# Final attention stage: scheduling of head 2's normalisation and of the first output-weight splits

A Trainium2 kernel in Tile, reviewed for correctness before it was run.

## The reference

~~~python
import math
import jax, jax.numpy as jnp
from jax import lax
import numpy as np
D_MODEL = 1024
BATCH = 1
SEQ = 1024
DEPTH = 1
MEM_LEN = 256
N_MLSTM_HEADS = 4
MLSTM_HEAD_DIM = 128
MLSTM_WIDTH = N_MLSTM_HEADS * MLSTM_HEAD_DIM
CONV_WIDTH = 4
MLSTM_CHUNK = 128
N_DIFF_HEADS = 4
DIFF_QK_DIM = 64
DIFF_V_DIM = 2 * DIFF_QK_DIM
DIFF_WIDTH = N_DIFF_HEADS * DIFF_V_DIM
Q_BLOCK = 128
N_MEM_HEADS = 4
MEM_HEAD_DIM = 128
MEM_WIDTH = N_MEM_HEADS * MEM_HEAD_DIM
MIX_WIDTH = MLSTM_WIDTH + DIFF_WIDTH + MEM_WIDTH
IN_WIDTHS = (MLSTM_WIDTH, MLSTM_WIDTH, MLSTM_WIDTH,
             2 * N_DIFF_HEADS * DIFF_QK_DIM, 2 * N_DIFF_HEADS * DIFF_QK_DIM, DIFF_WIDTH, DIFF_WIDTH,
             MEM_WIDTH, MEM_WIDTH)
IN_WIDTH = 4608
NORM_EPS = 1e-6
kernel_name = 'hybrid_mlstm_diffattn_memxattn'
def _split_cols(a, widths):
    offs = np.cumsum(widths)[:-1].tolist()
    return jnp.split(a, offs, axis=-1)
def rmsnorm(x, g):
    xf = x.astype(jnp.float32)
    y = xf * lax.rsqrt(jnp.mean(xf * xf, axis=-1, keepdims=True) + NORM_EPS)
    return (y * g.astype(jnp.float32)).astype(x.dtype)
def head_layernorm(h, g):
    mu = jnp.mean(h, axis=-1, keepdims=True)
    var = jnp.mean(jnp.square(h - mu), axis=-1, keepdims=True)
    y = (h - mu) * lax.rsqrt(var + NORM_EPS)
    y = y.reshape(h.shape[0], h.shape[1], -1)
    return y * g.astype(jnp.float32)
def causal_depthwise_conv(x, w, b):
    y = lax.conv_general_dilated(x, w[:, None, :], window_strides=(1,),
                                 padding=[(CONV_WIDTH - 1, 0)],
                                 dimension_numbers=('NWC', 'WIO', 'NWC'),
                                 feature_group_count=x.shape[-1])
    return y + b
def mlstm_chunkwise(q, k, v, i_pre, f_pre):
    B_, H_, S_, dh = q.shape
    L = MLSTM_CHUNK
    nc = S_ // L
    k = k * (dh ** -0.5)
    log_f = jax.nn.log_sigmoid(f_pre)
    def chunks(a):
        a = a.reshape((B_, H_, nc, L) + a.shape[3:])
        return jnp.moveaxis(a, 2, 0)
    qc, kc, vc, ic = chunks(q), chunks(k), chunks(v), chunks(i_pre)
    bc = jnp.cumsum(chunks(log_f), axis=-1)
    tri = jnp.tril(jnp.ones((L, L), dtype=bool))
    def step(carry, inp):
        C, n, m = carry
        qb, kb, vb, ib, bb = inp
        d = bb[..., :, None] - bb[..., None, :] + ib[..., None, :]
        d = jnp.where(tri, d, -jnp.inf)
        g = bb + m[..., None]
        m_t = jnp.maximum(g, jnp.max(d, axis=-1))
        s_qk = jnp.einsum('bhtk,bhsk->bhts', qb, kb) * jnp.exp(d - m_t[..., None])
        inter = jnp.exp(g - m_t)
        num = (jnp.einsum('bhts,bhsv->bhtv', s_qk, vb)
               + inter[..., None] * jnp.einsum('bhvk,bhtk->bhtv', C, qb))
        den = jnp.sum(s_qk, axis=-1) + inter * jnp.einsum('bhk,bhtk->bht', n, qb)
        h = num / jnp.maximum(jnp.abs(den), jnp.exp(-m_t))[..., None]
        b_end = bb[..., -1]
        a = b_end[..., None] - bb + ib
        m_new = jnp.maximum(b_end + m, jnp.max(a, axis=-1))
        wa = jnp.exp(a - m_new[..., None])
        decay = jnp.exp(b_end + m - m_new)
        C_new = decay[..., None, None] * C + jnp.einsum('bhs,bhsv,bhsk->bhvk', wa, vb, kb)
        n_new = decay[..., None] * n + jnp.einsum('bhs,bhsk->bhk', wa, kb)
        return (C_new, n_new, m_new), h
    init = (jnp.zeros((B_, H_, dh, dh), jnp.float32),
            jnp.zeros((B_, H_, dh), jnp.float32),
            jnp.zeros((B_, H_), jnp.float32))
    _, h = lax.scan(step, init, (qc, kc, vc, ic, bc))
    return jnp.moveaxis(h, 0, 2).reshape(B_, H_, S_, dh)
def diff_causal_attention(q, k, v, lam):
    S_ = q.shape[3]
    scale = DIFF_QK_DIM ** -0.5
    outs = []
    for j in range(S_ // Q_BLOCK):
        lo, hi = j * Q_BLOCK, (j + 1) * Q_BLOCK
        s = jnp.einsum('bhmqd,bhmkd->bhmqk', q[:, :, :, lo:hi], k[:, :, :, :hi]).astype(jnp.float32) * scale
        mask = jnp.arange(hi)[None, :] <= jnp.arange(lo, hi)[:, None]
        p = jax.nn.softmax(jnp.where(mask, s, -jnp.inf), axis=-1)
        pd = p[:, :, 0] - lam * p[:, :, 1]
        outs.append(jnp.einsum('bhqk,bhkd->bhqd', pd.astype(v.dtype), v[:, :, :hi]))
    return jnp.concatenate(outs, axis=2)
def setup_inputs(seed: int = 0) -> dict:
    key = jax.random.key(seed)
    ks = jax.random.split(key, 24)
    nrm = jax.random.normal
    f32 = jnp.float32
    H = N_MLSTM_HEADS
    b_i = 0.1 * nrm(ks[10], (DEPTH, H), f32)
    b_f = 3.0 + 3.0 * jax.random.uniform(ks[11], (DEPTH, H), f32)
    return {
        'x': nrm(ks[0], (BATCH, SEQ, D_MODEL), f32),
        'mem': nrm(ks[1], (BATCH, MEM_LEN, D_MODEL), f32),
        'norm_g': 1.0 + 0.02 * nrm(ks[2], (DEPTH, D_MODEL), f32),
        'w_in': nrm(ks[3], (DEPTH, D_MODEL, IN_WIDTH), f32) * D_MODEL ** -0.5,
        'conv_w': nrm(ks[4], (DEPTH, CONV_WIDTH, MLSTM_WIDTH), f32) * CONV_WIDTH ** -0.5,
        'conv_b': 0.01 * nrm(ks[5], (DEPTH, MLSTM_WIDTH), f32),
        'wq_m': nrm(ks[6], (DEPTH, H, MLSTM_HEAD_DIM, MLSTM_HEAD_DIM), f32) * MLSTM_HEAD_DIM ** -0.5,
        'wk_m': nrm(ks[7], (DEPTH, H, MLSTM_HEAD_DIM, MLSTM_HEAD_DIM), f32) * MLSTM_HEAD_DIM ** -0.5,
        'wv_m': nrm(ks[8], (DEPTH, H, MLSTM_HEAD_DIM, MLSTM_HEAD_DIM), f32) * MLSTM_HEAD_DIM ** -0.5,
        'w_if': nrm(ks[9], (DEPTH, 3 * MLSTM_WIDTH, 2 * H), f32) * (3 * MLSTM_WIDTH) ** -0.5,
        'b_if': jnp.concatenate([b_i, b_f], axis=-1),
        'mnorm_g': 1.0 + 0.02 * nrm(ks[12], (DEPTH, MLSTM_WIDTH), f32),
        'skip_m': 1.0 + 0.02 * nrm(ks[13], (DEPTH, MLSTM_WIDTH), f32),
        'lam_q1': 0.1 * nrm(ks[14], (DEPTH, DIFF_QK_DIM), f32),
        'lam_k1': 0.1 * nrm(ks[15], (DEPTH, DIFF_QK_DIM), f32),
        'lam_q2': 0.1 * nrm(ks[16], (DEPTH, DIFF_QK_DIM), f32),
        'lam_k2': 0.1 * nrm(ks[17], (DEPTH, DIFF_QK_DIM), f32),
        'dnorm_g': 1.0 + 0.02 * nrm(ks[18], (DEPTH, DIFF_WIDTH), f32),
        'mem_norm_g': 1.0 + 0.02 * nrm(ks[19], (DEPTH, D_MODEL), f32),
        'w_mem_kv': nrm(ks[20], (DEPTH, D_MODEL, 2 * MEM_WIDTH), f32) * D_MODEL ** -0.5,
        'w_out': nrm(ks[21], (DEPTH, MIX_WIDTH, D_MODEL), f32) * MIX_WIDTH ** -0.5,
        'final_g': 1.0 + 0.02 * nrm(ks[22], (D_MODEL,), f32),
    }
def reference(x, mem, norm_g, w_in, conv_w, conv_b, wq_m, wk_m, wv_m, w_if, b_if, mnorm_g, skip_m,
              lam_q1, lam_k1, lam_q2, lam_k2, dnorm_g, mem_norm_g, w_mem_kv, w_out, final_g):
    B_, S_, _ = x.shape
    Hm, dh = N_MLSTM_HEADS, MLSTM_HEAD_DIM
    Hd, Hc = N_DIFF_HEADS, N_MEM_HEADS
    for l in range(DEPTH):
        h = rmsnorm(x, norm_g[l])
        proj = h @ w_in[l]
        x_m, o_m, z_m, q_d, k_d, v_d, z_d, q_c, z_c = _split_cols(proj, IN_WIDTHS)
        x_cv = jax.nn.silu(causal_depthwise_conv(x_m, conv_w[l], conv_b[l]))
        xch = x_cv.reshape(B_, S_, Hm, dh)
        xmh = x_m.reshape(B_, S_, Hm, dh)
        q = jnp.einsum('bshd,hde->bshe', xch, wq_m[l])
        k = jnp.einsum('bshd,hde->bshe', xch, wk_m[l])
        v = jnp.einsum('bshd,hde->bshe', xmh, wv_m[l])
        qkv = jnp.concatenate([q, k, v], axis=2).reshape(B_, S_, 3 * MLSTM_WIDTH)
        gates = (qkv @ w_if[l] + b_if[l]).astype(jnp.float32)
        i_pre = jnp.transpose(gates[..., :Hm], (0, 2, 1))
        f_pre = jnp.transpose(gates[..., Hm:], (0, 2, 1))
        tr = lambda a: jnp.transpose(a.astype(jnp.float32), (0, 2, 1, 3))
        h_t = mlstm_chunkwise(tr(q), tr(k), tr(v), i_pre, f_pre)
        h_t = jnp.transpose(h_t, (0, 2, 1, 3))
        h_t = jax.nn.sigmoid(o_m.reshape(B_, S_, Hm, dh).astype(jnp.float32)) * h_t
        y_m = head_layernorm(h_t, mnorm_g[l]).astype(x.dtype)
        y_m = (y_m + skip_m[l] * x_cv) * jax.nn.silu(z_m)
        qd = jnp.transpose(q_d.reshape(B_, S_, Hd, 2, DIFF_QK_DIM), (0, 2, 3, 1, 4))
        kd = jnp.transpose(k_d.reshape(B_, S_, Hd, 2, DIFF_QK_DIM), (0, 2, 3, 1, 4))
        vd = jnp.transpose(v_d.reshape(B_, S_, Hd, DIFF_V_DIM), (0, 2, 1, 3))
        lam_init = 0.8 - 0.6 * math.exp(-0.3 * l)
        lam = (jnp.exp(jnp.sum(lam_q1[l].astype(jnp.float32) * lam_k1[l].astype(jnp.float32)))
               - jnp.exp(jnp.sum(lam_q2[l].astype(jnp.float32) * lam_k2[l].astype(jnp.float32)))
               + lam_init)
        od = jnp.transpose(diff_causal_attention(qd, kd, vd, lam), (0, 2, 1, 3))
        od = rmsnorm(od, dnorm_g[l].reshape(Hd, DIFF_V_DIM)) * (1.0 - lam_init)
        y_d = od.reshape(B_, S_, DIFF_WIDTH) * jax.nn.silu(z_d)
        kv = rmsnorm(mem, mem_norm_g[l]) @ w_mem_kv[l]
        km = kv[..., :MEM_WIDTH].reshape(B_, -1, Hc, MEM_HEAD_DIM)
        vm = kv[..., MEM_WIDTH:].reshape(B_, -1, Hc, MEM_HEAD_DIM)
        qc = q_c.reshape(B_, S_, Hc, MEM_HEAD_DIM)
        sc = jnp.einsum('bshd,bmhd->bhsm', qc, km).astype(jnp.float32) * MEM_HEAD_DIM ** -0.5
        pc = jax.nn.softmax(sc, axis=-1).astype(x.dtype)
        oc = jnp.einsum('bhsm,bmhd->bshd', pc, vm).reshape(B_, S_, MEM_WIDTH)
        y_c = oc * jax.nn.silu(z_c)
        y = jnp.concatenate([y_m, y_d, y_c], axis=-1) @ w_out[l]
        x = x + y
    return rmsnorm(x, final_g)
_first_inputs = setup_inputs
def setup_inputs(seed=0):
    import zlib
    import numpy as np
    out = dict(_first_inputs(seed))
    spreads = {}
    factors = {'norm_g': 3.08,
     'conv_b': 8.0,
     'mnorm_g': 200.0,
     'skip_m': 143.629,
     'lam_q1': 200.0,
     'dnorm_g': 200.0,
     'mem_norm_g': 59.701,
     'final_g': 22.327}
    for name, (base, spread) in spreads.items():
        noise = np.random.default_rng([zlib.crc32(name.encode()), seed]).standard_normal(out[name].shape)
        drawn = base * np.exp(spread * noise) if base else spread * noise
        out[name] = __import__('jax').numpy.asarray(drawn.astype(out[name].dtype))
    for name, factor in factors.items():
        out[name] = (out[name] * factor).astype(out[name].dtype)
    return out
_narrow_inputs = setup_inputs
def setup_inputs(seed=0):
    out = dict(_narrow_inputs(seed))
    wider = {'mnorm_g': 6.53, 'skip_m': 4.46, 'dnorm_g': 8.35, 'final_g': 3.16}
    for name, times in wider.items():
        mean = out[name].mean()
        out[name] = (mean + times * (out[name] - mean)).astype(out[name].dtype)
    return out
_drawn_inputs = setup_inputs
def setup_inputs(seed=0):
    import zlib
    import numpy as np
    out = dict(_drawn_inputs(seed))
    spreads = {}
    factors = {}
    for name, (base, spread) in spreads.items():
        noise = np.random.default_rng([zlib.crc32(name.encode()), seed]).standard_normal(out[name].shape)
        drawn = base * np.exp(spread * noise) if base else spread * noise
        out[name] = __import__('jax').numpy.asarray(drawn.astype(out[name].dtype))
    for name, factor in factors.items():
        out[name] = (out[name] * factor).astype(out[name].dtype)
    return out
~~~

## The kernel before

This version passed the check below.

Parts that the change does not touch are left out, as marked.

~~~python
from contextlib import ExitStack
import concourse.bass as bass
import concourse.tile as tile
from concourse import mybir
from concourse.masks import make_identity
from concourse._compat import with_exitstack
F32 = mybir.dt.float32
F32R = mybir.dt.float32r
BF16 = mybir.dt.bfloat16
AF = mybir.ActivationFunctionType
ALU = mybir.AluOpType
AX = mybir.AxisListType
P = 128
S = 1024
D = 1024
NB = 8
H = 4
EPS = 1e-6
NEG = -1.0e30
LAM_INIT = 0.2
CS = float(P) ** -0.5
POOL_LO = ("wkm0", "wkm1")
BUFS = {"h": 16, "w": 8, "g": 5, "qk": 14, "vd": 4, "p": 4, "pT": 2}
WIDE = ("qk",)
C_XM, C_OM, C_ZM, C_QD, C_KD, C_VD, C_ZD, C_QC, C_ZC = [512 * i for i in range(9)]
@with_exitstack
def hybrid_layer(ctx: ExitStack, tc: tile.TileContext, x, mem, norm_g, w_in, conv_w, conv_b, wq_m, wk_m,
# ... lines 28 to 34 left out
    cst = ctx.enter_context(tc.tile_pool(name="cst", bufs=1))
    sm = ctx.enter_context(tc.tile_pool(name="sm", bufs=3))
    ps = ctx.enter_context(tc.tile_pool(name="ps", bufs=2, space=bass.MemoryType.PSUM))
    dr = ctx.enter_context(tc.tile_pool(name="dr", bufs=1, space=bass.MemoryType.DRAM))
    big = ctx.enter_context(tc.tile_pool(name="big", bufs=1))
    def slot(tag, name, dt=F32, n=1024):
        tile_ = big.tile([P, max(n, 1032) if tag in WIDE else n], dt, tag=tag, bufs=BUFS[tag], name=name)
# ... lines 42 to 44 left out
    def pj(name):
        return ps.tile([P, 512], F32, tag="pj", name=name)
    def po(name):
        return ps.tile([P, 512], F32, tag="o", name=name)
    def pbig(name):
        return ps.tile([P, 1024], F32, tag="s", name=name)
    act.preload_act_table_set("natural_log_exp_and_others")
    ident = cst.tile([P, P], F32, name="ident")
    make_identity(nc, ident)
    identb = cst.tile([P, P], BF16, name="identb")
    dve.tensor_copy(out=identb, in_=ident)
    maskb = cst.tile([P, P], BF16, name="maskb")
# ... lines 57 to 59 left out
    mhalf = cst.tile([P, 8], F32, name="mhalf")
    dve.memset(mhalf, -0.5)
    def rsqrt_mean(dst, ssq, n, width, tag):
        t = sm.tile([P, 8], F32, tag="rs", name=f"rs_{tag}")
# ... lines 64 to 141 left out
    Y = dr.tile([NB, P, 12, P], F32, name="Yd")
# ... lines 143 to 145 left out
    def norm_transpose(src, blocks, g_, tag, sink):
        gbc, gsrc = g_
        for b in blocks:
# ... lines 149 to 153 left out
            ssq = sm.tile([P, 1], F32, tag="ssq", name=f"{tag}ssq{b}")
            act.activation(xn, xt, AF.Square, accum_out=ssq)
            rstd = sm.tile([P, 1], F32, tag="rstd", name=f"{tag}rstd{b}")
# ... lines 157 to 201 left out
    wcomb = cst.tile([P, 64], F32, name="wcomb")
# ... lines 203 to 246 left out
    def cross_core(h, t):
# ... lines 248 to 253 left out
        nb = sm.tile([P, 4], F32, tag="cnb", name=f"cnb{h}{t}")
# ... lines 255 to 257 left out
        sums = sm.tile([P, 4], F32, tag="csum", name=f"csum{h}{t}")
# ... lines 259 to 302 left out
    mn = cst.tile([P, H], F32, name="mn")
    sk = cst.tile([P, H], F32, name="sk")
    cb = cst.tile([P, H], F32, name="cb")
    cw = cst.tile([P, 4, H], F32, name="cw")
    bif = cst.tile([P, 8], F32, name="bif")
# ... lines 308 to 313 left out
    dnc = cst.tile([P, H], F32, name="dnc")
# ... lines 315 to 320 left out
    nlam = cst.tile([P, 1], F32, name="nlam")
    lt = lamt[:, 256:384].rearrange("p (i e) -> p i e", i=2)
    ls = cst.tile([P, 2], F32, name="ls")
# ... lines 324 to 346 left out
    DW = ["wqd0", "wkd0", "wqd1", "wkd1", "wzd0", "wqd2", "wkd2", "wzd1", "wqd3", "wkd3", "wzd2", "wzd3"]
# ... lines 348 to 383 left out
    def scores(h, j, m):
        if h not in od_:
            od_[h] = slot("qk", f"od{h}", n=1032)[:, :1024].rearrange("p (b c) -> p b c", b=NB)
            ssq_[h] = sm.tile([P, NB], F32, tag="dssq", name=f"dssq{h}")
        n = (j + 1) * P
        if m == 0:
            bk[h, j] = [sm.tile([P, 2], F32, tag=tg, name=f"{tg}{h}{j}") for tg in ("dnb", "dsum")] + [[]]
# ... lines 391 to 404 left out
        if m:
            rec = sm.tile([P, 3], F32, tag="drec", name=f"drec{h}{j}")
# ... lines 407 to 425 left out
    def values(h, j):
# ... lines 427 to 432 left out
        sq = sm.tile([P, P], F32, tag="dsq", name=f"dsq{h}{j}", bufs=2)
        act.activation(sq, acc, AF.Square, scale=rec[:, 0:1], accum_out=ssq[:, j:j + 1])
    def diff_norm(h, ts):
        od = od_[h]
        b0, b1 = 4 * ts[0], 4 * ts[-1] + 4
        rstd = sm.tile([P, NB], F32, tag="drstd", name=f"drstd{h}{b0}")
# ... lines 439 to 459 left out
    SOd = [dr.tile([P, 512], F32, name=f"SOd{b}") for b in range(NB)]
# ... lines 461 to 474 left out
    SG = half("SG").rearrange("p (b k c) -> p b k c", b=NB, k=8)
# ... lines 476 to 482 left out
    QKd = dr.tile([NB, P, 2, H, P], F32, name="QKd")
    KVd = dr.tile([NB, P, 1032], F32, name="KVd")
    SZd = [dr.tile([4, P, 512], F32, name=f"SZd{t}") for t in range(2)]
# ... lines 486 to 530 left out
    RBd = dr.tile([NB, 2, H, P], F32, name="RBd")
    DCd = dr.tile([H, NB], F32, name="DCd")
    dec = cst.tile([P, H, NB], F32, name="dec")
    colA = cst.tile([P, NB, H], F32, name="colA")
    colW = cst.tile([P, NB, H], F32, name="colW")
    colE = cst.tile([P, NB, H], F32, name="colE")
    def gates():
        G = cst.tile([P, NB, 8], F32, name="G")
        dve.tensor_reduce(out=G, in_=SG.rearrange("p b k c -> p b c k"), op=ALU.add, axis=AX.X)
        dve.tensor_tensor(out=G, in0=G, in1=bif.unsqueeze(1).broadcast_to([P, NB, 8]), op=ALU.add)
        LF = cst.tile([P, NB, H], F32, name="LF")
        L2 = cst.tile([P, NB, H], F32, name="L2")
# ... lines 543 to 566 left out
        mp = cst.tile([H, NB], F32, name="mp")
# ... lines 568 to 574 left out
        decr = cst.tile([H, NB], F32, name="decr")
# ... lines 576 to 646 left out
    def chunk_b(c):
# ... lines 648 to 669 left out
        r = sm.tile([P, 2, 2], F32, tag="mr", name=f"mr{c}")
# ... lines 671 to 673 left out
        dve.tensor_tensor(out=r4, in0=r4, in1=colE[:, c, :], op=ALU.max)
        dve.reciprocal(out=r4, in_=r4)
        u = t1[:, :512]
        for h in range(H):
            act.activation(hs(u, h), pn[h // 2][:, h % 2, :P], AF.Copy, scale=r4[:, h:h + 1])
    def chunk_out(c):
        t1 = cl_[c][1]
        u, ym = t1[:, :512], t1[:, 512:]
        soz = so_[c]
        dve.tensor_tensor(out=u, in0=u, in1=soz[:, :512], op=ALU.mult)
        mv = sm.tile([P, H, 2], F32, tag="mv", name=f"mv{c}")
        st = sm.tile([P, H, 6], F32, tag="bst", name=f"bst{c}")
        for h in range(H):
            dve.bn_stats(out=st[:, h, :], in_=hs(u, h))
        for h in range(H):
            dve.bn_aggr(out=mv[:, h, :], in_=st[:, h, :])
        rst = sm.tile([P, H], F32, tag="mrs", name=f"mrs{c}")
        dve.tensor_scalar(out=rst, in0=mv[:, :, 1], scalar1=EPS, scalar2=None, op0=ALU.add)
        pool.tensor_tensor(out=rst, in0=rst, in1=mhalf[:, :H], op=ALU.pow)
        for h in range(H):
            dve.tensor_scalar(out=hs(u, h), in0=hs(u, h), scalar1=mv[:, h, 0:1], scalar2=rst[:, h:h + 1], op0=ALU.subtract,
                              op1=ALU.mult)
        pt = po(f"mt{c}")
        for h in range(H):
            pe.transpose(out=hs(pt, h), in_=hs(u, h), identity=ident)
        for h in range(H):
            dve.scalar_tensor_tensor(out=hs(ym, h), in0=hs(pt, h), scalar=mn[:, h:h + 1], in1=hs(ym, h),
                                     op0=ALU.mult, op1=ALU.add)
        dve.tensor_tensor(out=ym, in0=ym, in1=soz[:, 512:], op=ALU.mult)
        store(out=Y[c, :, 0:4, :], in_=ym.rearrange("p (h s) -> p h s", h=H))
    wo, wor_ = {}, {}
    KORD = (4, 5, 0, 1, 2, 3)
    CORD = (4, 5, 6, 7, 0, 1, 2, 3)
    WO = [(kp, nh) for kp in KORD for nh in range(2)]
    def fetch_wo(n):
        wov = w_out.rearrange("(k p) c -> p k c", p=P)
        while len(wor_) < min(n, len(WO)):
            kp, nh = WO[len(wor_)]
            raw = wor_[kp, nh] = slot("vd" if len(wor_) % 5 < 3 else "qk", f"wor{kp}{nh}")
            load(out=raw.rearrange("p (k c) -> p k c", k=2),
                 in_=wov[:, 2 * kp:2 * kp + 2, nh * 512:(nh + 1) * 512])
    def split_wo(kps):
        for kp in kps:
            for nh in range(2):
                i = WO.index((kp, nh))
                fetch_wo(i + 5)
                hi, lo = wo[kp, nh] = [slot("w" if kp > 3 else "h", f"wo{kp}{nh}{part}", F32R) for part in range(2)]
                raw = wor_[kp, nh]
                if i < 6 and i % 2 == 0:
                    pool.tensor_scalar(out=hi, in0=raw, scalar1=1.0, scalar2=0.0, op0=ALU.mult, op1=ALU.add)
                else:
                    act.activation(hi, raw, AF.Copy)
                (dve if i in (6, 7) else pool).tensor_tensor(out=lo, in0=raw, in1=hi.bitcast(F32), op=ALU.subtract)
    yp_, yd_, xr_, accs_ = {}, {}, {}, {}
    def y_load(c, rtag="p"):
        yr = slot(rtag, f"yr{c}")
        load(out=yr, in_=Y[c, :, 0:8, :].rearrange("p k s -> p (k s)"))
        yh, yl = yp_[c] = slot("qk", f"yh{c}", F32R), slot("qk", f"yl{c}", F32R)
        split(yh, yl, yr)
    def yd_load(c):
        yr = slot("p", f"ydr{c}")[:, :384]
        load(out=yr, in_=Y[c, :, 8:11, :].rearrange("p k s -> p (k s)"))
        yd = yd_[c] = slot("pT", f"yd{c}", F32R)
        split(yd[:, :384], yd[:, 512:896], yr)
        xr = xr_[c] = slot("qk", f"xr{c}")
        load(out=xr, in_=x[c * P:(c + 1) * P, :])
    def product_steps(c, nh, kps, c0=0, n_=512, acc=None):
        if c == CORD[1] and (c, 0) not in accs_:
            two = pbig(f"op{c}")
            accs_[c, 0], accs_[c, 1] = two[:, :512], two[:, 512:]
        elif (c, nh) not in accs_:
            accs_[c, nh] = pj(f"op{c}{nh}")
        acc = accs_[c, nh] if acc is None else acc
        for kp in kps:
            for k in (2 * kp, 2 * kp + 1):
                if k == 7:
                    yp = [hs(y7[c // 4], c % 4), hs(y7[c // 4], c % 4, 512)]
                elif 4 <= k < 7:
                    yp = [hs(yd_[c], k - 4), hs(yd_[c], k - 4, 512)]
                else:
                    yp = [hs(y_, k if k < 4 else k - 4) for y_ in yp_[c]]
                o = (k % 2) * 512 + c0
                for n, (a_, b_) in enumerate(((0, 0), (0, 1), (1, 0))):
                    pe.matmul(acc[:, c0:c0 + n_], lhsT=yp[a_], rhs=wo[kp, nh][b_][:, o:o + n_],
                              start=k == 2 * KORD[0] and n == 0, stop=k == 2 * KORD[-1] + 1 and n == 2)
                    yield
    def products(*a):
        run(product_steps(*a))
    def out_block(c, kps=KORD):
        xr = xr_[c]
        fs = sm.tile([P, 2], F32, tag="fssq", name=f"fssq{c}")
        fr = sm.tile([P, 1], F32, tag="rstd", name=f"frstd{c}")
        if c == CORD[-1]:
            xg = slot("qk", f"xg{c}")
            fs3 = sm.tile([P, 4], F32, tag="fssq3", name="fssq3", bufs=1)
            last = po("oplast")
            for i, (nh, c0, n_) in enumerate(((0, 0, 512), (1, 0, 256), (1, 256, 256))):
                products(c, nh, KORD, c0, n_, last if i == 2 else None)
                acc = (last if i == 2 else accs_[c, nh])[:, c0:c0 + n_]
                cs = slice(nh * 512 + c0, nh * 512 + c0 + n_)
                dve.tensor_tensor(out=xr[:, cs], in0=acc, in1=xr[:, cs], op=ALU.add)
                act.activation(acc, xr[:, cs], AF.Square, accum_out=fs3[:, i:i + 1])
                dve.tensor_tensor(out=xg[:, cs], in0=xr[:, cs], in1=fg[:, cs], op=ALU.mult)
            dve.tensor_reduce(out=fr, in_=fs3[:, :3], op=ALU.add, axis=AX.X)
            rsqrt_mean(fr, fr, D, 1, f"f{c}")
            act.activation(xr[:, :512], xg[:, :512], AF.Copy, scale=fr)
            store(out=out[c * P:(c + 1) * P, :512], in_=xr[:, :512])
            dve.tensor_scalar(out=xr[:, 512:], in0=xg[:, 512:], scalar1=fr, scalar2=None, op0=ALU.mult)
            nc.scalar.dma_start(out=out[c * P:(c + 1) * P, 512:], in_=xr[:, 512:])
            return
        for nh in range(2):
            products(c, nh, kps)
        for nh in range(2):
            acc = accs_[c, nh]
            cs = slice(nh * 512, (nh + 1) * 512)
            dve.tensor_tensor(out=xr[:, cs], in0=acc, in1=xr[:, cs], op=ALU.add)
            act.activation(acc, xr[:, cs], AF.Square, accum_out=fs[:, nh:nh + 1])
        dve.tensor_tensor(out=fr, in0=fs[:, 0:1], in1=fs[:, 1:2], op=ALU.add)
        rsqrt_mean(fr, fr, D, 1, f"f{c}")
        for nh in range(2):
            cs = slice(nh * 512, (nh + 1) * 512)
            dve.scalar_tensor_tensor(out=xr[:, cs], in0=xr[:, cs], scalar=fr, in1=fg[:, cs], op0=ALU.mult, op1=ALU.mult)
            store(out=out[c * P:(c + 1) * P, cs], in_=xr[:, cs])
    vd = [slot("vd", f"vd{h}").rearrange("p (b c) -> p b c", b=NB) for h in range(H)]
    for h in range(H):
        zm_head(h)
    chunk_load(0)
    chunk_load(1)
    chunk_a(0)
    w2 = None
    for c in range(NB):
        if c + 2 < NB:
            chunk_load(c + 2)
        out_load(c)
        if c + 1 < NB:
            chunk_a(c + 1)
        if c % 4 == 0:
            w2 = load_w256(f"wvd{c // 4}")
        vd_block(c // 4, 2 * (c % 4), w2)
        chunk_b(c)
        vd_block(c // 4, 2 * (c % 4) + 1, w2)
        if c:
            chunk_out(c - 1)
    chunk_out(NB - 1)
    run(proj_steps(0))
    ctx.enter_context(tc.manual_schedule(engines={mybir.EngineType.PE}))
    MM = 0.232
    block_us = lambda j: 2 * (2 * 0.058 * (j + 1) + 0.04) + 0.11 * (j + 1) + 0.224 * (j + 1)
    pend = {"T": None, "V": None}
    todo = []
    def fill(n):
        while n > 0 and todo:
            try:
                next(todo[0])
                n -= 1
            except StopIteration:
                todo.pop(0)
        return n
    def step(blk, n):
        parts = [n // 4 + (i < n % 4) for i in range(4)]
        if blk:
            scores(*blk, 0)
        fill(parts[0])
        if pend["V"]:
            values(*pend["V"])
        fill(parts[1])
        if blk:
            scores(*blk, 1)
        fill(parts[2])
        if pend["T"]:
            turn(*pend["T"])
        fill(parts[3])
        pend["V"], pend["T"] = pend["T"], blk
    def stage(blocks, n_mm, after=None):
        span = n_mm * MM + sum(block_us(j) for _, j in blocks)
        done, used = 0.0, 0
        for i, (h, j) in enumerate(blocks):
            want = max(0, round(((i + 1) * span / len(blocks) - done - block_us(j)) / MM))
            want = min(want, n_mm - used)
            step((h, j), want)
            used += want
            done += want * MM + block_us(j)
            if after:
                after(i)
    def tail(h):
        def f(i):
            if i == 1 and h:
                diff_norm(h - 1, (0, 1))
            if i == 3 and h:
                diff_out(h - 1, (0, 1))
        return f
    JS = (0, 7, 1, 6, 2, 5, 3, 4)
    for h in range(H - 1):
        todo += [proj_steps(h + 1), z_steps(h)]
        stage([(h, j) for j in JS], 144, tail(h))
        fill(1000)
    c0, c1, c2 = CORD[:3]
    y_load(c0, "qk")
    todo.append(z_steps(3))
    def last(i):
        if i == 1:
            diff_norm(2, (0, 1))
            todo.extend(product_steps(c0, nh, KORD[:2]) for nh in range(2))
        if i == 2:
            diff_out(2, (0, 1))
            split_wo(KORD[:2])
        if i == 4:
            split_wo(KORD[2:4])
            todo.extend(product_steps(c0, nh, KORD[2:4]) for nh in range(2))
        if i == 6:
            y_load(c1)
    stage([(3, j) for j in JS], 96, last)
    todo.extend(product_steps(c1, nh, KORD[:4]) for nh in range(2))
    step(None, 12)
    step(None, 12)
    diff_norm(3, (1,))
    split_wo(KORD[4:])
    yd_load(c0)
    fill(24)
    diff_out(3, (1,))
    diff_norm(3, (0,))
    fill(1000)
    yd_load(c1)
    fg = slot("qk", "fg")
    load(out=fg, in_=final_g.partition_broadcast(P))
    for i, c in enumerate(CORD):
        if 0 < i < NB - 1:
            y_load(CORD[i + 1])
            yd_load(CORD[i + 1])
        out_block(c, KORD if i > 1 else KORD[4:])
        if i == 0:
            diff_out(3, (0,))
_INS = ['x', 'mem', 'norm_g', 'w_in', 'conv_w', 'conv_b', 'wq_m', 'wk_m', 'wv_m', 'w_if', 'b_if', 'mnorm_g', 'skip_m',
        'lam_q1', 'lam_k1', 'lam_q2', 'lam_k2', 'dnorm_g', 'mem_norm_g', 'w_mem_kv', 'w_out', 'final_g']
_OUTS = [((1, 1024, 1024), 'float32')]
def kernel(**inputs):
    import numpy as _np
    import concourse.bacc as _bacc
    import concourse.tile as _tile
    from concourse import mybir as _mybir
    from concourse.bass_utils import run_bass_kernel_spmd as _run
    nc = _bacc.Bacc("TRN2", target_bir_lowering=False, num_devices=1)
    arrays, args = {}, []
    for name in _INS:
        a = _np.ascontiguousarray(inputs[name])
        arrays[f"in_{name}_dram"] = a
        args.append(nc.dram_tensor(f"in_{name}_dram", a.shape, _mybir.dt.from_np(a.dtype), kind="ExternalInput").ap())
    for i, (shape, dtype) in enumerate(_OUTS):
        dt = _mybir.dt.from_np(_np.dtype(dtype))
        args.append(nc.dram_tensor(f"out_{i}_dram", shape, dt, kind="ExternalOutput").ap())
    with _tile.TileContext(nc, schedule_with_timeline_sim=True) as tc:
        hybrid_layer(tc, *args)
    r = _run(nc, [arrays], core_ids=[0])
    got = tuple(r.results[0][f"out_{i}_dram"] for i in range(len(_OUTS)))
    return got[0]
~~~

## The change

During head 3's eight attention blocks, filler matmuls keep the tensor engine busy: the last gate projection, then the first output products for row block `c0`. The change brings the first output-weight splits forward from after the third block to after the first, together with head 2's `diff_norm`. The weight parts are then made before the product steps that use them are queued. DMA, Pool and ScalarE also get more time to prepare `wo` for `KORD[:2]`.

~~~diff
--- before.py
+++ after.py
@@ -870,14 +870,14 @@
     c0, c1, c2 = CORD[:3]
     y_load(c0, "qk")
     todo.append(z_steps(3))
     def last(i):
-        if i == 1:
+        if i == 0:
             diff_norm(2, (0, 1))
+            split_wo(KORD[:2])
             todo.extend(product_steps(c0, nh, KORD[:2]) for nh in range(2))
         if i == 2:
             diff_out(2, (0, 1))
-            split_wo(KORD[:2])
         if i == 4:
             split_wo(KORD[2:4])
             todo.extend(product_steps(c0, nh, KORD[2:4]) for nh in range(2))
         if i == 6:
~~~

## The check

The check is the build for the chip, then a run in the instruction-level simulator with its race detector on. The run must end, and the outputs must be finite and agree with the reference within bounds. The ways it can end:

A. it passes
B. a data race: two accesses to the same memory (SBUF, PSUM or DRAM) that nothing orders, a PSUM bank conflict among them
C. a semaphore race: a wait that different increments can meet, or an increment or clear that is not ordered with a wait and can change what the wait sees
D. deadlock or hang: instructions wait on each other for ever, whether the build finds the cycle, the simulator stops, or the run times out
E. NaN or inf turns up in an output or on the way
F. wrong values: finite, but they differ from the reference by more than the check allows
G. a read of memory that was never written or still holds another tile's data, or an access out of bounds
H. the build refuses the kernel: no space, an operand or instruction that the hardware rules do not allow, or a check of the builder such as low-precision accumulation
I. the chip stops the program with an error

## The review, before the run

**Head 2's last block against `diff_norm(2, (0, 1))` (least trusted).** `step` is a two-stage delay line. It runs `values(*pend["V"])`, then `turn(*pend["T"])`, and ends with `pend["V"], pend["T"] = pend["T"], blk`. A block's `values` is therefore emitted two steps after its `scores`.

`JS` ends in 3, 4, so the trace across the stage boundary is:
- End of head 2's stage: V = (2,3), T = (2,4). The `fill(1000)` that follows drains `todo` only and leaves `pend` alone.
- Head 3, i = 0: `values(2,3)`, `turn(2,4)`. Then V = (2,4), T = (3,0).
- `after(0)`: the new code calls `diff_norm(2, (0, 1))`.
- Head 3, i = 1: `values(2,4)` is emitted only here.

In `diff_norm`, `b0, b1 = 4 * ts[0], 4 * ts[-1] + 4` gives 0 to 8, so block 4 is included. Column 4 of head 2's `ssq` is produced by `accum_out=ssq[:, j:j + 1]` in `values(2,4)`. The `od` columns of block 4 are produced in the same call (those lines are left out).

At `after(0)` neither has a writer earlier in the program. Dependency tracking cannot make a read wait for a write traced later; it orders the later write after the read. This is not a race but a read of missing data.

Two other places confirm the two-step lag. `tail` uses `i == 1` for the same job, and the end of the kernel runs `step(None, 12)` twice before `diff_norm(3, (1,))`.

What the read finds:
- `ssq` has tag `dssq` with three slots, and head 2 is the third user. Column 4 is either never written (NaN) or left over from head 0.
- `od` sits in a `qk` slot, a heavily reused tag of 14. Block 4 most likely still belongs to an earlier tile, which the simulator refuses.
- If neither were caught, `values(2,4)` would later put unnormalised data in block 4. `diff_out(2)` would then store rows 512 to 639 wrong but finite.

**`wo` for kp 4 and 5.** Splitting before queueing is safe: every `wo[kp, nh]` exists before a product step reads it. The products still follow `z_steps(3)` in `todo`.

**`w` slots.** The two kps need 2 × 2 × 2 = 8 tiles against `BUFS["w"]` = 8. Some may wait for `z_steps(3)` to release its weights. Those matmuls precede the products on the tensor engine, and no visible line makes them wait for `wo`.

**`vd` slots.** Raw tiles 0, 1 and 2 take `vd` slots. The third may wait for head 2's V, whose last reader is `values(2,4)` at i = 1. That call does not depend on the raw tile, so there is no cycle.

**`qk` slots.** Raw tiles 3 and 4 are now written before `od3`'s first write in `values(3,0)`. Head 3's operands (six), two `od`, three `y` tiles and two raw tiles come to roughly 13 of 14. This looks safe, though the omitted lines prevent an exact count.

**PSUM.** `accs_[c0, nh]` still takes its `pj` tiles after the gate projection. Product order and `start`/`stop` flags are unchanged.

**Filler count.** `block_us` gives 21, 3 and 18 fillers for the first three steps. Products begin only after the gate projection, apparently 48 matmuls, so they start no earlier than before.

**Numerics and semaphores.** No arithmetic changes, and no semaphore is written by hand.

The main doubt is whether the missing data is reported as a bad read or first as NaN.

Chances: A 3%, B 2%, C 1%, D 5%, E 15%, F 11%, G 60%, H 2%, I 1%.

Forecast: G.

## The result

The version read memory that it had not written, or went out of bounds.

~~~text
RuntimeError: Attempt to read data for sbuf tensor dssq2_5370 (id: 567) accessed memory that's partially uninitialized
~~~

## The repair

A later version passed the same check. Against the failing version:

~~~diff
--- before.py
+++ after.py
@@ -866,20 +866,22 @@
     for h in range(H - 1):
         todo += [proj_steps(h + 1), z_steps(h)]
         stage([(h, j) for j in JS], 144, tail(h))
         fill(1000)
     c0, c1, c2 = CORD[:3]
     y_load(c0, "qk")
     todo.append(z_steps(3))
     def last(i):
         if i == 0:
+            split_wo(KORD[:1])
+        if i == 1:
             diff_norm(2, (0, 1))
-            split_wo(KORD[:2])
+            split_wo(KORD[1:2])
             todo.extend(product_steps(c0, nh, KORD[:2]) for nh in range(2))
         if i == 2:
             diff_out(2, (0, 1))
         if i == 4:
             split_wo(KORD[2:4])
             todo.extend(product_steps(c0, nh, KORD[2:4]) for nh in range(2))
         if i == 6:
             y_load(c1)
     stage([(3, j) for j in JS], 96, last)
~~~

## Why

The fault is the move of `diff_norm(2, (0, 1))` from `if i == 1:` to `if i == 0:` inside `last`. At that point one block of head 2 has not yet been through `values`.

`step` delays each block by two calls. It runs `values(*pend["V"])` and `turn(*pend["T"])` on older blocks, and ends with `pend["V"], pend["T"] = pend["T"], blk`. A block whose `scores` run in one step has its `values` traced two steps later. `fill(1000)` between stages advances `todo` and does not touch `pend`.

With `JS = (0, 7, 1, 6, 2, 5, 3, 4)` the calls count out as follows:
- Head 2's eight steps trace `values` for (1,3), (1,4), (2,0), (2,7), (2,1), (2,6), (2,2), (2,5).
- Head 3's step at i = 0 traces `values(2,3)` and `turn(2,4)`.
- `after(0)` then traces `diff_norm(2, (0, 1))`.
- Head 3's step at i = 1 traces `values(2,4)`.

`values` writes one column per block: `accum_out=ssq[:, j:j + 1]`. When `diff_norm` is traced, columns 0, 1, 2, 3, 5, 6 and 7 of `dssq2` have a writer and column 4 has none. In `diff_norm`, `b0, b1 = 4 * ts[0], 4 * ts[-1] + 4` gives 0 and 8 for `(0, 1)`, so the range includes column 4.

Tile takes its order from the traced program. The read in `diff_norm` cannot wait for a write that appears later; that write is ordered after the read instead. The simulator therefore finds a tile with seven columns written and one not: `sbuf tensor dssq2_5370 (id: 567) accessed memory that's partially uninitialized`. The tensor name and the word "partially" both fit this count.

The repair puts `diff_norm(2, (0, 1))` back under `if i == 1:`. `stage` calls `after(1)` when the step for i = 1 is complete, so `values(2,4)` has been traced and column 4 has its writer. The read then depends on that write. This is a cure, because the data exists when it is read; nothing is filled in to quiet the check. `tail` already used `i == 1` for the earlier heads, for the same reason.

The other changed lines do not bear on this fault. `split_wo(KORD[:1])` at i = 0 and `split_wo(KORD[1:2])` at i = 1 spread the weight splits over two blocks; they neither read nor write `ssq`. The `todo.extend` line for `product_steps` also returns to i = 1, and it touches only the output products.

Some points stay open:
- The lines of `diff_norm` that read `ssq` are left out, so the exact instruction is not named.
- The run stopped at this read. Whether block 4 of head 2's `od` would also have been refused is not shown.
- Moving only the `diff_norm` call back, with `split_wo(KORD[:2])` left at i = 0, is the smallest repair the trace suggests. It was not run, and nothing shows whether the split of the weights over two steps was needed.

## On a chip

The code says yes: the read would still be ordered before `values(2,4)`, so column 4 would take whatever that slot of SBUF held. Block 4 of head 2 would very likely be normalised too early, giving wrong values in rows 512 to 639 without an error. This rests on the code and on the order Tile gives it; no chip run is shown, and the part of `diff_norm` that uses `od` is left out.

## The review in hindsight

The review forecast G and had the cause. The deciding step was to carry `pend` across the stage boundary, which showed that `values(2,4)` is emitted only at i = 1, and then to check that `b0, b1` covers block 4. Its use of `tail`'s `i == 1` as a second witness was sound.

It named `ssq` column 4 and head 2's `od` as two candidate reads without choosing between them; the tool stopped on `dssq2`. Its remark that the column might hold a value "left over from head 0" was a hedge; the message reports uninitialised memory. Neither point affected the letter.

## What to carry to other kernels

When a consumer is moved earlier in a software pipeline with delayed stages, count which producer call has been traced at the new place, including blocks carried over from the previous stage. Tile orders a read after writes traced before it; it cannot hold a read for a write traced later. Compare the new place with sibling call sites: the same job done at `i == 1` for other heads is a sign that the lag is two steps. A tile filled one column per block is a good place to count, since a single missing block leaves it partly unwritten.
